# A change to a kernel

A Trainium2 kernel in raw Bass. Each change is traced through the code before it is run; then its result is given, and at the end why.

## The inputs

From the reference program:

~~~python
D_MODEL = 1024
BATCH = 1
SEQ = 256
DEPTH = 1
N_MIXERS = 3
N_LAYERS_A = len(range(0, DEPTH, N_MIXERS))
N_LAYERS_B = len(range(1, DEPTH, N_MIXERS))
N_LAYERS_C = len(range(2, DEPTH, N_MIXERS))
RMS_EPS = 1e-6
N_MOD = 6
FFN_HIDDEN = -(-8 * D_MODEL // (3 * 256)) * 256
NSA_HEAD_DIM = 64
NSA_HEADS = D_MODEL // NSA_HEAD_DIM
NSA_KV_GROUPS = 4
NSA_HEADS_PER_GROUP = NSA_HEADS // NSA_KV_GROUPS
CMP_LEN = 32
CMP_STRIDE = 16
CMP_HIDDEN = 2 * NSA_HEAD_DIM
SEL_LEN = 64
SEL_TOPK = 16
WINDOW = 512
NSA_Q_BLOCK = SEL_LEN
NSA_SCALE = NSA_HEAD_DIM ** -0.5
SEL_BIG = 1e9
NSA_IN = NSA_HEADS * NSA_HEAD_DIM + 6 * NSA_KV_GROUPS * NSA_HEAD_DIM + 3 * NSA_HEADS
RWKV_HEAD_DIM = 64
RWKV_HEADS = D_MODEL // RWKV_HEAD_DIM
DECAY_LORA = 64
AAA_LORA = 64
GATE_LORA = 128
RWKV_GN_EPS = 64e-5
POOL_WINDOWS = (2, 4, 8, 16)
POOL_GROUPS = len(POOL_WINDOWS)
POOL_GROUP_DIM = D_MODEL // POOL_GROUPS
kernel_name = "hybrid_nsa_rwkv7_pool_adaln_trunk"
~~~

The reference program's inputs, by name, type and shape:

~~~text
x: float32 [1, 256, 1024]
c: float32 [1, 1024]
ada_w: float32 [1, 1024, 6144]
ada_b: float32 [1, 6144]
norm_mix_w: float32 [1, 1024]
norm_ffn_w: float32 [1, 1024]
ffn_w_gate: float32 [1, 1024, 2816]
ffn_w_up: float32 [1, 1024, 2816]
ffn_w_down: float32 [1, 2816, 1024]
nsa_w_in: float32 [1, 1024, 2608]
nsa_cmp_pos: float32 [1, 2, 32, 64]
nsa_cmp_w1: float32 [1, 2, 2048, 128]
nsa_cmp_w2: float32 [1, 2, 128, 64]
nsa_qk_norm: float32 [1, 4, 64]
nsa_w_out: float32 [1, 1024, 1024]
rwkv_mu: float32 [0, 6, 1024]
rwkv_w_rkv: float32 [0, 3, 1024, 1024]
rwkv_w0: float32 [0, 1024]
rwkv_wd_a: float32 [0, 1024, 64]
rwkv_wd_b: float32 [0, 64, 1024]
rwkv_a0: float32 [0, 1024]
rwkv_wa_a: float32 [0, 1024, 64]
rwkv_wa_b: float32 [0, 64, 1024]
rwkv_wg_a: float32 [0, 1024, 128]
rwkv_wg_b: float32 [0, 128, 1024]
rwkv_k_k: float32 [0, 1024]
rwkv_k_a: float32 [0, 1024]
rwkv_r_k: float32 [0, 16, 64]
rwkv_ln_w: float32 [0, 1024]
rwkv_ln_b: float32 [0, 1024]
rwkv_w_out: float32 [0, 1024, 1024]
pool_w: float32 [0, 4, 256, 256]
pool_b: float32 [0, 1024]
pool_scale: float32 [0, 1024]
~~~

## The kernel

This version passes the check below. Parts that the changes do not touch are left out, as marked.

~~~python
from contextlib import ExitStack
import concourse.bass as bass
from concourse import mybir
F32 = mybir.dt.float32
F32R = mybir.dt.float32r
ALU = mybir.AluOpType
ACT = mybir.ActivationFunctionType
AX_X = mybir.AxisListType.X
P = 128
MASKED = 1e30
HUGE = 3e38
EPS = 1e-6
GELU_C = 0.7978845608028654
GELU_A = 0.044715
def spread(ap, axis, n):
    ap = ap.unsqueeze(axis)
    shape = list(ap.shape)
    shape[axis] = n
    return ap.to_broadcast(shape)
def trunk_kernel(nc, x, c, ada_w, ada_b, norm_mix_w, norm_ffn_w, w_gate, w_up, w_down,
                 w_in, cmp_pos, cmp_w1, cmp_w2, qk_norm, w_out, out):
    _, SEQ, D = x.shape
    F = w_gate.shape[2]
    DK = qk_norm.shape[2]
    H = w_out.shape[1] // DK
    G = (w_in.shape[2] - H * DK - 3 * H) // (6 * DK)
    HG = H // G
    L = cmp_pos.shape[2]
    STRIDE = L // 2
    NC = (SEQ - L) // STRIDE + 1
    TT = SEQ // P
    KD = D // P
    NP = G // 2
    QD, KV = H * DK, G * DK
    NB = D // 512
    NJ = F // 256
    SCALE = float(DK) ** -0.5
    assert TT == 2 and KD == 8 and NP == 2 and DK == 64 and HG == 4 and L == 32 and F == NJ * 256
    HALF = 1024
    NRAW, NRING = 3, 6
    START = {"c": 0, "s": 4, "w": 8, "gates": 12, "q0": 14, "q1": 18, "out": 22}
    FFN0 = START["out"] + KD
    COLUMN = {"q0": 0, "q1": NP * HG * DK, "c": QD, "s": QD + 2 * KV, "w": QD + 4 * KV, "gates": QD + 6 * KV}
    NAT = {("s", 0): 0, ("s", 1): 1, ("w", 0): 2, ("w", 1): 3, ("q0", 0): 4, ("q0", 1): 5, ("q1", 0): 6, ("q1", 1): 7}
    ROOT = {use: n for n, use in enumerate(
        ["x", ("s", 0), ("s", 1), ("w", 0), ("w", 1), "kc", ("q0", 0), ("q0", 1), ("q1", 0), ("q1", 1),
         ("x2", 0), ("x2", 1)])}
    FIRST_BLOCK = ["G0", "U0", "G1", "U1", "D0"]
    BLOCK = ["G0", "U0", "D1", "G1", "U1", "D0"]
    def half_at(j, what):
        if isinstance(j, int) and j == 0:
            return FFN0 + FIRST_BLOCK.index(what)
        return FFN0 + 5 + 6 * (j - 1) + (0 if isinstance(j, int) and j == NJ else BLOCK.index(what))
    def slot_of(j, what):
        if isinstance(j, int):
            return half_at(j, what) % NRING
        return (FFN0 + 5 + BLOCK.index(what)) % NRING
    STEPS = [(pr, tt, i) for pr in range(NP) for tt in range(TT) for i in range(HG)]
    NS = len(STEPS)
    LAG = 3
    Q1_STEP = 7
    Q1_AT = {0: 2, 1: 3}
    LATE_BEHIND = {}
    for n, q in zip(range(START["s"], START["gates"]), ((0,), (1, 2), (3,), (4, 5), (6,), (7, 8), (9,), (10,))):
        LATE_BEHIND[n] = q
    for n, q in zip(range(START["q0"], START["q1"]), ((11, 12), (13,), (14,), (15,))):
        LATE_BEHIND[n] = q
    LATE_STEP = {m: range(16 + 2 * (m - 7), 18 + 2 * (m - 7)) for m in range(7, 15)}
    order = [("c", tt, kv) for tt in range(TT) for kv in range(2)]
    order += [("hid",), ("gates",), ("k", 0), ("k", 1), ("cw2",), ("kc",), ("q", 0, 0), ("q", 0, 1), ("cs", 0, 0), ("cs", 0, 1)]
    for m in range(NS + LAG):
        if m == Q1_STEP:
            order += [("q", 1, 0), ("q", 1, 1)]
        if m == NS // 2:
            order += [("cs", 1, 0), ("cs", 1, 1)]
        if m >= LAG:
            pr, tt, i = STEPS[m - LAG]
            order += [("p", m - LAG, b) for b in range(tt + 1)]
            if i == HG - 1:
                order += [("pc", pr, tt, a) for a in range(2)]
    order += [("gm", 0), ("gm", 1), ("shf",), ("scf",), ("gf", 0), ("gf", 1)]
    T_AT = {use: n for n, use in enumerate(order)}
    with ExitStack() as ctx:
        def sem(name):
            return ctx.enter_context(nc.semaphore(name))
        base = (nc.sbuf_base + 31) // 32 * 32
        here = [base]
        def sized(shape):
            n = 4
            for s in shape[1:]:
                n *= s
            return (n + 31) // 32 * 32
        def at(name, shape, offset, dt=F32):
            return nc.alloc_sbuf_tensor_at(name, shape, dt, offset=offset)
        def sb(name, shape, dt=F32):
            offset = here[0]
            here[0] += sized(shape)
            return at(name, shape, offset, dt)
        def region(nbytes):
            offset = here[0]
            here[0] += nbytes
            return offset
# ... lines 103 to 112 left out
        W_MIX, W_FFN, SC_MIX, SH_MIX, SC_FFN, SH_FFN, C_IN, C_ACT = range(8)
        cols = sb("cols", [P, 8, KD])
        c_rep = sb("c_rep", [P, KD, 32])
        rows = sb("rows", [P, 2, 512])
        ada_bias = sb("ada_bias", [P, 512])
# ... lines 118 to 120 left out
        cw2 = sb("cw2", [P, 2, DK])
        qk_col = sb("qk_col", [P, 4])
        pos_col = sb("pos_col", [P, 2, STRIDE])
        norm_nat = sb("norm_nat", [8, 2, P])
        gates = sb("gates", [P, TT, 3 * H])
# ... lines 126 to 129 left out
        qk_nat = sb("qk_nat", [4, 2, DK])
        pos_nat = sb("pos_nat", [2 * STRIDE, 2, DK])
# ... lines 132 to 163 left out
        NLATE = (4, 3)
# ... lines 165 to 178 left out
        bank = [ctx.enter_context(nc.psum_tensor(f"bank{i}", [P, 512], F32)) for i in range(8)]
        x_in = [sem(f"x_in{t}") for t in range(TT)]
        c_in, norm_in, qk_in, pos_in, cw2_in, cw1_in = (sem(n) for n in ("c_in", "norm_in", "qk_in", "pos_in", "cw2_in", "cw1_in"))
        bias_in = [sem(f"bias_in{g}") for g in range(3)]
# ... lines 183 to 198 left out
        copied, squared, scaled = sem("copied"), sem("squared"), sem("scaled")
        gates_ready = sem("gates_ready")
        t_filled, t_drained = sem("t_filled"), sem("t_drained")
# ... lines 202 to 210 left out
        def unit_of(n):
            return n // 2
        def raw_half(n, width=HALF):
            return raw[:, unit_of(n) % NRAW, (n % 2) * width:(n % 2 + 1) * width]
        def raw_ffn(what):
            slot = (START["out"] + KD) // 2 % NRAW + "GUD".index(what[0])
            f = int(what[1])
            if what[0] == "D":
                return raw[:, slot % NRAW, f * HALF:(f + 1) * HALF]
            return raw[:, slot % NRAW, :].rearrange("p (k n) -> p k n", n=256)[:, :, f * P:(f + 1) * P]
        def split_parts(tensor, slot, what):
            v = tensor[:, slot, :]
            return v if what[0] == "D" else v.rearrange("p (k n) -> p k n", n=P)
        def ffn_unit(j, what):
            return (FFN0 // 2) + 3 * j + "GUD".index(what[0])
        def owner(j, what):
            return j - 1 if what == "D1" else j
        def width_of(n):
            return KD // 2 * 3 * H if START["gates"] <= n < START["q0"] else HALF
        block = ctx.enter_context(nc.Block())
        @block.sync
        def _(sp):
            for t in range(TT):
                sp.dma_start(x_sb[:, t, :], x[0, t * P:(t + 1) * P, :]).then_inc(x_in[t], 16)
            ada_v = ada_w[0].rearrange("(p k) n -> p k n", k=KD)
            def load(u, src, cols_of=2 * HALF, shape=None):
                dst = raw[:, u % NRAW, 0:cols_of]
                if shape:
                    dst = dst.rearrange("p (k n) -> p k n", n=shape)
                sp.dma_start(dst, src).then_inc(raw_in[u % NRAW], 16)
            def free(u):
                if u >= NRAW:
                    sp.wait_ge(lo_done, 2 * (u - NRAW) + 2)
            for k in range(KD):
                sp.dma_start(ada_e[k][:], ada_v[:, k, 0:2048].rearrange("p (j n) -> p j n", j=4)).then_inc(ada_in[k], 16)
            w_in_v = w_in[0].rearrange("(k p) n -> p k n", p=P)
            def load_in(name, part):
                u = START[name] // 2 + part
                free(u)
                if name == "gates":
                    load(u, w_in_v[:, :, COLUMN[name]:COLUMN[name] + 3 * H], KD * 3 * H, 3 * H)
                else:
                    load(u, w_in_v[:, 4 * part:4 * part + 4, COLUMN[name]:COLUMN[name] + 512], shape=512)
            def load_out(part):
                u = START["out"] // 2 + part
                free(u)
                pr, i = part // 2, 2 * (part % 2)
                v = w_out[0].rearrange("(r a i d) n -> r a d i n", r=NP, a=2, i=HG)
                for a in range(2):
                    sp.dma_start(raw[64 * a:64 * a + 64, u % NRAW, :].rearrange("p (i n) -> p i n", i=2),
                                 v[pr, a, :, i:i + 2, :]).then_inc(raw_in[u % NRAW], 8 * 2)
            def load_late(q):
                g, h, k = q // 16, q // 8 % 2, q % 8
                n, slot = q % 16, q % 16 % NLATE[g]
                if n >= NLATE[g]:
                    sp.wait_ge(late_used, q - NLATE[g] + 1)
                elif g == 0:
                    sp.wait_ge(h_ready, 4)
                else:
                    sp.wait_ge(used, START["out"])
                src = ada_v[:, k, 2048 * (g + 1):2048 * (g + 2)].rearrange("p (j n) -> p j n", j=4)[:, :, 256 * h:256 * h + 256]
                sp.dma_start(ada_l[g][slot][:], src).then_inc(late_in[g][slot], 16)
            for part in range(2):
                load_in("c", part)
            load_in("s", 0)
            w1_v = cmp_w1[0].rearrange("v (a l d) f -> v a d l f", a=2, l=STRIDE)
            sp.wait_ge(ada_used, KD)
            for kv in range(2):
                for a in range(2):
                    sp.dma_start(cw1[64 * a:64 * a + 64, kv, :, :], w1_v[kv, a]).then_inc(cw1_in, 16)
            for q in range(2):
                load_late(q)
# ... lines 283 to 303 left out
            def load_ffn(j, what):
                if isinstance(j, int) and j == 0:
                    free(FFN0 // 2 + "GUD".index(what))
                else:
                    last = {"G": (j - 1, "G1"), "U": (j - 1, "U1"), "D": (j, "D1")}[what]
                    if isinstance(j, int) and j == 1 and what != "D":
                        sp.wait_ge(lo_done, half_at(0, last[1]) + 1)
                    else:
                        jj, w = last
                        sp.wait_ge(lo_done, FFN0 + 5 + 6 * (jj - 1) + BLOCK.index(w) + 1)
                slot = (FFN0 // 2 + "GUD".index(what)) % NRAW
                if what == "D":
# ... lines 316 to 334 left out
            for tt in range(TT):
                for nb in range(NB):
                    sp.wait_ge(out_ready, tt * NB + nb + 1)
                    sp.dma_start(out[0, tt * P:(tt + 1) * P, nb * 512:nb * 512 + 512],
                                 out_sb[:, tt, nb * 512:nb * 512 + 512]).then_inc(out_done, 16)
            sp.wait_ge(out_done, 16 * TT * NB)
        @block.gpsimd
        def _(gp):
            g = nc.gpsimd
            n_pool = [0]
            def link(ins):
                n_pool[0] += 1
                ins.then_inc(pool, 1)
                gp.wait_ge(pool, n_pool[0])
# ... lines 349 to 351 left out
            g.affine_select(out=ident[:], in_=ident[:], compare_op=ALU.not_equal, fill=1.0, base=0,
                            pattern=[[-1, P]], channel_multiplier=1).then_inc(consts, 1)
            def root(use, n, parts=P):
                k = ROOT[use]
                gp.wait_ge(var_ready, k + 1)
                g.tensor_tensor(roots[0:parts, k, 0:n], sums[0:parts, k, 0:n], minus_half[0:parts, 0:n], ALU.pow).then_inc(root_ready, 1)
# ... lines 358 to 391 left out
            root(("q0", 1), 2 * HG)
            def normalise(m):
                n = P * (STEPS[m][1] + 1)
                gp.wait_ge(weight_ready, m + 1)
                for ab in range(4):
                    last = g.tensor_scalar(prob[:, m % 4, ab, 0:n], prob[:, m % 4, ab, 0:n], weight[:, m % 4, ab:ab + 1], 1.0,
                                           ALU.mult, ALU.mult)
                last.then_inc(p_ready, 1)
            for m in range(NS):
                if m == 5:
                    root(("q1", 0), 2 * HG)
                    root(("q1", 1), 2 * HG)
                normalise(m)
            root(("x2", 0), 1)
            root(("x2", 1), 1)
        @block.scalar
        def _(act):
            s = nc.scalar
            act.dma_start(cols[:, C_IN, :], c[0].rearrange("(p k) -> p k", k=KD)).then_inc(c_in, 16)
            act.dma_start(norm_nat[:, 0, :], norm_mix_w[0].rearrange("(k p) -> k p", p=P)).then_inc(norm_in, 16)
            act.dma_start(norm_nat[:, 1, :], norm_ffn_w[0].rearrange("(k p) -> k p", p=P)).then_inc(norm_in, 16)
            for a in range(2):
                act.dma_start(qk_nat[:, a, :], qk_norm[0]).then_inc(qk_in, 16)
            for kv in range(2):
                act.dma_start(pos_nat[STRIDE * kv:STRIDE * (kv + 1), :, :],
                              cmp_pos[0, kv].rearrange("(a l) d -> l a d", a=2)).then_inc(pos_in, 16)
            act.dma_start(cw2[:], cmp_w2[0].rearrange("v f d -> f v d")).then_inc(cw2_in, 16)
            def load_bias(gr):
                for j in range(4):
                    b = 4 * gr + j
                    act.dma_start(ada_bias[32 * j:32 * j + 32, :],
                                  ada_b[0:1, 512 * b:512 * b + 512].to_broadcast([32, 512])).then_inc(bias_in[gr], 16)
            load_bias(0)
            act.wait_ge(c_in, 16)
            s.activation(cols[:, C_ACT, :], cols[:, C_IN, :], ACT.Tanh, scale=0.5).then_inc(c_tanh, 1)
            n_own = [0]
            def hi(n):
                w = width_of(n)
                act.wait_ge(raw_in[unit_of(n) % NRAW], raw_target(n))
                if n >= NRING:
                    act.wait_ge(used, n - NRING + 1)
                s.activation(w_hi[:, n % NRING, 0:w], raw_half(n, w), ACT.Copy).then_inc(hi_done, 1)
            def raw_target(n):
                u = unit_of(n)
                return 16 * sum(2 if START["out"] // 2 <= v < FFN0 // 2 else 1 for v in range(u % NRAW, u + 1, NRAW))
            def hi_ffn(j, what):
                o = owner(j, what)
                slot = (FFN0 // 2 + "GUD".index(what[0])) % NRAW
                act.wait_ge(raw_in[slot], ffn_target(slot, o))
                n = half_at(j, what)
                act.wait_ge(used, n - NRING + 1)
                r = slot_of(j, what)
                s.activation(split_parts(w_hi, r, what), raw_ffn(what), ACT.Copy).then_inc(hi_done, 1)
            def ffn_target(slot, o):
                before = 16 * sum(2 if START["out"] // 2 <= v < FFN0 // 2 else 1 for v in range(slot, FFN0 // 2, NRAW))
                return before + 16 * (o + 1)
            DONE = {name: START[name] + (2 if name == "gates" else 4) for name in START}
            PREV = dict(zip(list(NAT)[2:], list(NAT)))
            def square(name, tt, bk, width):
                act.wait_ge(used, DONE[name])
                if (name, tt) in PREV:
                    act.wait_ge(var_ready, ROOT[PREV[name, tt]] + 1)
                s.activation(sq[:, NAT[name, tt] % 2, 0:width], bank[bk][:, 0:width], ACT.Square).then_inc(squared, 1)
            def keys(name, tt, bk, br):
                square(name, tt, bk, KV)
                s.activation(v_nat[:, tt, br, :], bank[bk][:, KV:2 * KV], ACT.Copy).then_inc(copied, 1)
# ... lines 458 to 484 left out
            for n in range(12, 15):
                hi(n)
            act.wait_ge(t_filled, T_AT["hid",] + 1)
            hid = bank[4 + T_AT["hid",] % 2][:, 0:128].rearrange("p (v n) -> p v n", v=2)[:, :, 0:G * NC]
            s.activation(gel_t[:], hid, ACT.Square).then_inc(gel_sq, 1)
            for n in range(15, 16):
                hi(n)
# ... lines 492 to 495 left out
            hi(16)
            act.wait_ge(used, DONE["gates"])
            s.activation(gates_t[:], bank[6][0:3 * H, 0:SEQ], ACT.Tanh, scale=0.5).then_inc(gates_done, 1)
            for n in range(17, 20):
                hi(n)
            act.wait_ge(t_filled, T_AT["cw2",] + 1)
            kcb = bank[4 + T_AT["cw2",] % 2]
            s.activation(kc_nat[:, 0, :], kcb[0:G * NC, 0:DK], ACT.Square, accum_out=sums[0:G * NC, ROOT["kc"], 1:2]).then_inc(kc_sum, 1)
            for n in range(20, 22):
                hi(n)
# ... lines 506 to 508 left out
            load_bias(2)
            def c_exp(pr):
                act.wait_ge(cs_ready, pr + 1)
                s.activation(cprob[:, pr], cprob[:, pr], ACT.Exp, scale=-1.0).then_inc(ce_ready, 1)
            def exps(m):
                n = P * (STEPS[m][1] + 1)
                for ab in range(4):
                    act.wait_ge(max_ready, 4 * m + ab + 1)
                    v = prob[:, m % 4, ab, 0:n]
                    s.activation(v, v, ACT.Exp, bias=negmax[:, m % 4, ab:ab + 1], scale=-1.0,
                                 accum_out=den[:, m % 4, ab:ab + 1]).then_inc(exp_ready, 1)
            def o_part(v):
                pr, tt = v // TT, v % TT
                act.wait_ge(pv_done, v + 1)
                s.activation(o_hi[:, tt, HG * pr:HG * pr + HG, :], bank[6][:, :].rearrange("p (i n) -> p i n", i=HG),
                             ACT.Copy).then_inc(ohi_ready, 1)
            c_exp(0)
            ahead = {0: 22, 1: 23, 2: 24, 4: 25, 5: 26, 6: 27}
            for m in range(NS + LAG):
                if m == NS // 2:
                    c_exp(1)
                if m < NS:
                    exps(m)
                if m in ahead:
                    hi(ahead[m])
                if m == 4:
                    for tt in range(TT):
                        square("q1", tt, 6 + tt, 512)
                if m > LAG and (m - LAG) % HG == 0:
                    o_part((m - LAG) // HG - 1)
            o_part(NP * TT - 1)
            for n in (28, 29):
                hi(n)
            for what in FIRST_BLOCK[0:3]:
                hi_ffn(0, what)
# ... lines 544 to 565 left out
            def act_gate(j, f):
                act.wait_ge(used, half_at(j, f"U{f}") + 1)
                s.activation(th[:, f, :], bank[4 + f][:, 0:256], ACT.Tanh, scale=0.5).then_inc(th_ready, 1)
                act.wait_ge(act_ready, 2 * j + f + 1)
                s.activation(act_hi[:, f, :], act_f[:, f, :], ACT.Copy).then_inc(ahi_ready, 1)
# ... lines 571 to 575 left out
            def act_block(j):
                for what in ("G1", "U1", "D0"):
                    hi_ffn(j, what)
                act_gate(j, 0)
                for what in ("G0", "U0"):
                    hi_ffn(j + 1, what)
                act_gate(j, 1)
                hi_ffn(j + 1, "D1")
# ... lines 584 to 592 left out
        def _(ve):
            v = nc.vector
            n_dve = [0]
            def link(ins):
                n_dve[0] += 1
                ins.then_inc(dve, 1)
                ve.wait_ge(dve, n_dve[0])
            def mean_eps(use, n, size, parts=P):
                v.tensor_scalar(sums[0:parts, ROOT[use], 0:n], sums[0:parts, ROOT[use], 0:n], 1.0 / size, EPS,
                                ALU.mult, ALU.add).then_inc(var_ready, 1)
# ... lines 603 to 609 left out
            link(v.tensor_tensor(cols[:, C_ACT, :], cols[:, C_ACT, :], cols[:, C_IN, :], ALU.mult))
            v.tensor_copy(c_rep[:], spread(cols[:, C_ACT, :], 2, 32)).then_inc(c_ready, 1)
            ve.wait_ge(root_ready, ROOT["x"] + 1)
            for t in range(TT):
# ... lines 614 to 619 left out
            link(v.tensor_copy(pos_col[:], pb[:, 32:64].rearrange("p (a k) -> p a k", a=2)))
            def lo(n):
                w = width_of(n)
                ve.wait_ge(hi_done, n + 1)
                v.tensor_tensor(w_lo[:, n % NRING, 0:w], raw_half(n, w), w_hi[:, n % NRING, 0:w].bitcast(F32), ALU.subtract).then_inc(lo_done, 1)
            def lo_ffn(j, what):
                ve.wait_ge(hi_done, half_at(j, what) + 1)
                r = slot_of(j, what)
                v.tensor_tensor(split_parts(w_lo, r, what), raw_ffn(what), split_parts(w_hi, r, what).bitcast(F32),
                                ALU.subtract).then_inc(lo_done, 1)
            def rows_of(gr, bk):
                ve.wait_ge(ada_used, KD) if gr == 0 else ve.wait_ge(late_used, 16 * gr)
                ve.wait_ge(bias_in[gr], 64)
                v.tensor_tensor(rows[:, gr % 2, :], bank[bk][:, :], ada_bias[:], ALU.add).then_inc(rows_ready, 1)
            def columns_in(b, j0):
                return b[:, :].rearrange("p (q j r) -> p j q r", q=4, j=4)[:, j0:j0 + 2, :, 0]
            def as_rows(c):
                return cols[:, c, :].rearrange("p (j q) -> p j q", q=4)
# ... lines 638 to 642 left out
            def modulate(i):
                for k in (2 * i, 2 * i + 1):
                    last = v.tensor_scalar(h_f[:, k, :], bank[i][:, (k % 2) * 256:(k % 2) * 256 + 256],
                                           cols[:, SC_MIX, k:k + 1], cols[:, SH_MIX, k:k + 1], ALU.mult, ALU.add)
                last.then_inc(hf_ready, 1)
            def h_rest(i):
                ve.wait_ge(hhi_ready, i + 1)
                v.tensor_tensor(h_lo[:, 2 * i:2 * i + 2, :], h_f[:, 2 * i:2 * i + 2, :], h_hi[:, 2 * i:2 * i + 2, :].bitcast(F32),
                                ALU.subtract).then_inc(h_ready, 1)
            modulate(0)
            h_rest(0)
            lo(0)
            modulate(2)
            h_rest(1)
            h_rest(2)
            lo(1)
            h_rest(3)
            for n in range(2, 7):
                lo(n)
            def t_bank(*use):
                ve.wait_ge(t_filled, T_AT[use] + 1)
                return bank[4 + T_AT[use] % 2]
            def drained(*use, ins):
                ins.then_inc(t_drained, 1)
            def spread_blocks(tt, kv):
                b = t_bank("c", tt, kv)
                for a in range(2):
                    first = (0, 1)[a] if tt == 0 else 0
                    n = (8, 7)[a] if tt == 0 else (7, 8)[a]
                    at_n = 8 * tt + first - a
                    src = b[64 * a:64 * a + 64, :].rearrange("p (g n l) -> p g l n", g=G, l=STRIDE)
                    dst = blocks[64 * a:64 * a + 64, kv].rearrange("p l (g n) -> p g l n", g=G)
                    for g in range(G):
                        last = v.tensor_tensor(dst[:, g, :, at_n:at_n + n], src[:, g, :, first:first + n],
                                               spread(pos_col[64 * a:64 * a + 64, kv, :], 2, n), ALU.add)
                drained("c", tt, kv, ins=last)
            def head_sums(name, tt, heads):
                k = NAT[name, tt]
                ve.wait_ge(squared, k + 1)
                link(v.tensor_reduce(sums[:, ROOT[name, tt], 0:heads], sq[:, k % 2, 0:heads * DK].rearrange("p (h d) -> p h d", d=DK), AX_X, ALU.add))
                v.tensor_scalar(sums[:, ROOT[name, tt], 0:heads], sums[:, ROOT[name, tt], 0:heads], 1.0 / DK, EPS,
                                ALU.mult, ALU.add).then_inc(var_ready, 1)
            def head_scale(name, tt, dst, bk, heads):
                ve.wait_ge(root_ready, ROOT[name, tt] + 1)
                if name[0] != "q":
                    ve.wait_ge(copied, NAT[name, tt] + 3)
                r = roots[:, ROOT[name, tt], 0:heads]
                if name[0] == "q":
                    v.tensor_tensor(dst.rearrange("p (i a d) -> p a i d", a=2, d=DK), bank[bk][:, :].rearrange("p (a i d) -> p a i d", a=2, d=DK),
                                    spread(r.rearrange("p (a i) -> p a i", a=2), 3, DK), ALU.mult).then_inc(scaled, 1)
                else:
                    v.tensor_tensor(dst.rearrange("p (h d) -> p h d", d=DK), bank[bk][:, 0:heads * DK].rearrange("p (h d) -> p h d", d=DK),
                                    spread(r, 2, DK), ALU.mult).then_inc(scaled, 1)
# ... lines 696 to 709 left out
            link(v.tensor_scalar(gel_t[:], gel_t[:], GELU_A, 1.0, ALU.mult, ALU.add))
            v.tensor_tensor(gel_t[:], gel_t[:], hid, ALU.mult).then_inc(gel_in, 1)
            lo(15)
            ve.wait_ge(gel_tanh, 1)
            link(v.tensor_scalar(gel_t[:], gel_t[:], 0.5, 0.5, ALU.mult, ALU.add))
            v.tensor_tensor(gel[:], gel_t[:], hid, ALU.mult).then_inc(t_drained, 1)
            for tt in range(TT):
                head_sums("w", tt, G)
# ... lines 718 to 720 left out
            b = t_bank("gates")
            v.tensor_scalar(gates[:], b[:, 0:TT * 3 * H].rearrange("p (t n) -> p t n", t=TT), 0.5, 0.5, ALU.mult, ALU.add).then_inc(t_drained, 1)
            for tt in range(TT):
                b = t_bank("k", tt)
# ... lines 725 to 733 left out
            v.tensor_scalar(sums[0:G * NC, ROOT["kc"], 0:1], sums[0:G * NC, ROOT["kc"], 1:2], 1.0 / DK, EPS,
                            ALU.mult, ALU.add).then_inc(var_ready, 1)
            ve.wait_ge(root_ready, ROOT["kc"] + 1)
            for a in range(2):
                last = v.tensor_scalar(kc_nat[:, a, :], b[0:G * NC, 0:DK], roots[0:G * NC, ROOT["kc"], 0:1], None, ALU.mult)
# ... lines 739 to 741 left out
            def queries(pr):
                for tt in range(TT):
                    b = t_bank("q", pr, tt)
                    v.tensor_scalar(qT[:, pr, tt], b[:, :].rearrange("p (i n) -> p i n", i=HG), qk_col[:, 0:1], None, ALU.mult).then_inc(t_drained, 1)
# ... lines 746 to 748 left out
            b = t_bank("kc")
            v.tensor_scalar(kcT[:], b[:, 0:G * NC], qk_col[:, 1:2], None, ALU.mult).then_inc(t_drained, 1)
            for tt in range(TT):
                head_scale("q0", tt, q_nat[:, tt, :], tt, 2 * HG)
            queries(0)
            ve.wait_ge(bias_ready, 1)
            def c_scores(pr):
                cp = cprob[:, pr]
                for a in range(2):
                    b = t_bank("cs", pr, a)
                    last = v.tensor_tensor(cp[:, a * TT * HG:(a + 1) * TT * HG, :], b[:, 0:TT * HG * NC].rearrange("p (t n) -> p t n", n=NC),
                                           cbias[:, pr, a], ALU.add)
                    last.then_inc(t_drained, 1)
                ve.wait_ge(t_drained, T_AT["cs", pr, 1] + 1)
                link(v.tensor_reduce(cstat[:, 0, :], cp, AX_X, ALU.min))
                v.tensor_tensor(cp, cp, spread(cstat[:, 0, :], 2, NC), ALU.subtract).then_inc(cs_ready, 1)
            def c_weights(pr):
                cp = cprob[:, pr]
                ve.wait_ge(ce_ready, pr + 1)
                for a in range(2):
                    last = v.tensor_tensor(cp[:, a * TT * HG:(a + 1) * TT * HG, :], cp[:, a * TT * HG:(a + 1) * TT * HG, :], cmask[:], ALU.mult)
                link(last)
                link(v.tensor_reduce(cstat[:, 1, :], cp, AX_X, ALU.add))
                link(v.tensor_scalar(cstat[:, 1, :], cstat[:, 1, :], 1e-30, None, ALU.max))
                link(v.reciprocal(cstat[:, 2, :], cstat[:, 1, :]))
                for a in range(2):
                    h0 = (2 * pr + a) * HG
                    last = v.tensor_tensor(cstat[:, 3, a * TT * HG:(a + 1) * TT * HG].rearrange("p (t i) -> p t i", t=TT),
                                           cstat[:, 2, a * TT * HG:(a + 1) * TT * HG].rearrange("p (t i) -> p t i", t=TT),
                                           gates[:, :, h0:h0 + HG], ALU.mult)
                link(last)
                v.tensor_tensor(cp, cp, spread(cstat[:, 3, :], 2, NC), ALU.mult).then_inc(cp_ready, 1)
            def maxima(m):
                pr, tt, i = STEPS[m]
                n = P * (tt + 1)
                ve.wait_ge(s_ready, m + 1)
                if m >= 4:
                    ve.wait_ge(t_filled, T_AT["p", m - 4, STEPS[m - 4][1]] + 1)
                for a in range(2):
                    h = (2 * pr + a) * HG + i
                    for br in range(2):
                        v.tensor_tensor_reduce(prob[:, m % 4, 2 * a + br, 0:n], bank[2 * (m % 2) + a][:, br * n:(br + 1) * n],
                                               bias[:, h, 2 * P - n:2 * P], 1.0, HUGE, ALU.add, ALU.min,
                                               negmax[:, m % 4, 2 * a + br:2 * a + br + 1]).then_inc(max_ready, 1)
            def weights(m):
                pr, tt, i = STEPS[m]
                ve.wait_ge(exp_ready, 4 * m + 4)
                link(v.reciprocal(recip[:, m % 4, :], den[:, m % 4, :]))
                gt = gates[:, tt, H:3 * H].rearrange("p (b r a i) -> p r i a b", b=2, r=NP, a=2)[:, pr, i]
                v.tensor_tensor(weight[:, m % 4, :].rearrange("p (a b) -> p a b", a=2), recip[:, m % 4, :].rearrange("p (a b) -> p a b", a=2),
                                gt, ALU.mult).then_inc(weight_ready, 1)
            def take_p(m):
                pr, tt, i = STEPS[m]
                if pr > 0 and i == 0:
                    ve.wait_ge(pv_done, tt + 1)
                if tt == 0:
                    b = t_bank("p", m, 0)
                    v.tensor_copy(pt[0][:, :, :, 0, i * P:(i + 1) * P], b[:, :].rearrange("p (a b n) -> p a b n", a=2, b=2)).then_inc(t_drained, 1)
                else:
                    for a in range(2):
                        b = t_bank("p", m, a)
                        v.tensor_copy(pt[1][:, a, :, :, i * P:(i + 1) * P], b[:, :].rearrange("p (b k n) -> p b k n", b=2, k=2)).then_inc(t_drained, 1)
            def take_pc(pr, tt):
                if pr * TT + tt > 0:
                    ve.wait_ge(pv_done, pr * TT + tt)
                for a in range(2):
                    b = t_bank("pc", pr, tt, a)
                    v.tensor_copy(pcT[:, a, :], b[0:NC, :]).then_inc(t_drained, 1)
            def o_rest(n):
                pr, tt = n // TT, n % TT
                ve.wait_ge(ohi_ready, n + 1)
                v.tensor_tensor(o_lo[:, tt, HG * pr:HG * pr + HG, :], bank[6][:, :].rearrange("p (i n) -> p i n", i=HG),
                                o_hi[:, tt, HG * pr:HG * pr + HG, :].bitcast(F32), ALU.subtract).then_inc(o_ready, 1)
            c_scores(0)
            ahead = {0: 22, 1: 23, 2: 24, 4: 25, 5: 26, 6: 27}
            for m in range(NS + LAG):
                if m == Q1_STEP:
                    queries(1)
                if m == NS // 2:
                    c_scores(1)
                if m < NS:
                    maxima(m)
                if m == Q1_STEP - 1:
                    for tt in range(TT):
                        head_scale("q1", tt, q_nat[:, tt, :], 6 + tt, 2 * HG)
                if m in (0, NS // 2):
                    c_weights(0 if m == 0 else 1)
                if 1 <= m <= NS:
                    weights(m - 1)
                if m == 5:
                    for tt in range(TT):
                        head_sums("q1", tt, 2 * HG)
                if m in ahead:
                    lo(ahead[m])
                if m >= LAG:
                    pr, tt, i = STEPS[m - LAG]
                    take_p(m - LAG)
                    if i == HG - 1:
                        take_pc(pr, tt)
                if m > LAG and (m - LAG) % HG == 0:
                    o_rest((m - LAG) // HG - 1)
                if m == 15:
                    rows_of(2, 7)
            o_rest(NP * TT - 1)
            for n in (28, 29):
                lo(n)
            for nb in range(NB):
                b = t_bank("gm", nb)
                v.tensor_copy(gm_b[:, nb * 512:nb * 512 + 512], b[:, :]).then_inc(t_drained, 1)
            v.tensor_copy(as_rows(SH_FFN), columns_in(t_bank("shf"), 2)).then_inc(t_drained, 1)
            v.scalar_tensor_tensor(out=as_rows(SC_FFN), in0=columns_in(t_bank("scf"), 0), scalar=1.0, in1=as_rows(W_FFN),
                                   op0=ALU.add, op1=ALU.mult).then_inc(t_drained, 1)
            for what in FIRST_BLOCK[0:3]:
                lo_ffn(0, what)
            for tt in range(TT):
                if tt == 1:
                    for what in FIRST_BLOCK[3:]:
                        lo_ffn(0, what)
                ve.wait_ge(y_done, 1) if tt == 0 else ve.wait_ge(used, FFN0)
                for nb in range(NB):
                    link(v.tensor_tensor(mixed[:, nb, :], bank[tt * NB + nb][:, :], gm_b[:, nb * 512:nb * 512 + 512], ALU.mult))
# ... lines 870 to 888 left out
            def dve_gate(j, f):
                ve.wait_ge(th_ready, 2 * j + f + 1)
                v.scalar_tensor_tensor(out=sg[:, f, :], in0=th[:, f, :], scalar=1.0, in1=bank[4 + f][:, 0:256],
                                       op0=ALU.add, op1=ALU.mult).then_inc(dve, 1)
                ve.wait_ge(dve, n_dve[0] + 2 * j + f + 1)
                v.scalar_tensor_tensor(out=act_f[:, f, :], in0=sg[:, f, :], scalar=0.5, in1=bank[4 + f][:, 256:512],
                                       op0=ALU.mult, op1=ALU.mult).then_inc(act_ready, 1)
                ve.wait_ge(ahi_ready, 2 * j + f + 1)
                v.tensor_tensor(act_lo[:, f, :], act_f[:, f, :], act_hi[:, f, :].bitcast(F32), ALU.subtract).then_inc(a_ready, 1)
# ... lines 898 to 902 left out
            def dve_block(j):
                for what in ("G1", "U1", "D0"):
                    lo_ffn(j, what)
                dve_gate(j, 0)
                for what in ("G0", "U0"):
                    lo_ffn(j + 1, what)
                dve_gate(j, 1)
                lo_ffn(j + 1, "D1")
# ... lines 911 to 930 left out
        def _(pe):
            t = nc.tensor
            def mm3(dst, l_hi, l_lo, r_hi, r_lo, start, stop):
                t.matmul(dst, l_hi, r_hi, start=start, stop=False, skip_group_check=True)
                t.matmul(dst, l_hi, r_lo, start=False, stop=False, skip_group_check=True)
                return t.matmul(dst, l_lo, r_hi, start=False, stop=stop, skip_group_check=True)
# ... lines 937 to 958 left out
            def turn_rows(b, gr):
                for q in range(4):
                    last = t.transpose(b[:, q * P:(q + 1) * P], rows[:, gr % 2, q * P:(q + 1) * P], ident[:, :])
                return last
            pe.wait_ge(rows_ready, 1)
            turn_rows(bank[5], 0).then_inc(mix_cols, 1)
            def late(q):
                g, h, k = q // 16, q // 8 % 2, q % 8
                slot = q % 16 % NLATE[g]
                pe.wait_ge(late_in[g][slot], 16 * (q % 16 // NLATE[g] + 1))
                for j in range(4):
                    last = t.matmul(bank[7][32 * j:32 * j + 32, 256 * h:256 * h + 256], c_rep[:, k, :], ada_l[g][slot][:, j, :],
                                    start=(k == 0), stop=(k == KD - 1))
                last.then_inc(late_used, 1)
# ... lines 973 to 986 left out
            def t_bank(*use):
                n = T_AT[use]
                if n >= 2:
                    pe.wait_ge(t_drained, n - 1)
                return bank[4 + n % 2]
            def turn_kv(tt, kv):
                pe.wait_ge(copied, tt + 1)
                b = t_bank("c", tt, kv)
                for g in range(G):
                    last = t.transpose(b[:, g * P:(g + 1) * P], kcv[:, tt, kv * G + g].rearrange("p a d -> p (a d)"), ident[:, :])
                last.then_inc(t_filled, 1)
            def hidden(kv):
                if kv == 0:
                    t_bank("hid")
                    pe.wait_ge(cw1_in, 64)
                    pe.wait_ge(t_drained, T_AT["c", 1, 1] + 1)
                b = bank[4 + T_AT["hid",] % 2]
                for l in range(STRIDE):
                    last = t.matmul(b[:, kv * 64:kv * 64 + G * NC], cw1[:, kv, l, :], blocks[:, kv, l, :], start=(l == 0), stop=(l == STRIDE - 1))
                if kv:
                    last.then_inc(t_filled, 1)
            def turn_k(tt):
                pe.wait_ge(scaled, 3 + tt)
                b = t_bank("k", tt)
                for br in range(2):
                    for pr in range(NP):
                        last = t.transpose(b[:, (br * NP + pr) * P:(br * NP + pr + 1) * P], k_nat[:, tt, br, pr * P:(pr + 1) * P], ident[:, :])
                last.then_inc(t_filled, 1)
# ... lines 1015 to 1035 left out
            for hh in range(4):
# ... lines 1037 to 1045 left out
                if hh == 2:
                    pe.wait_ge(t_drained, T_AT["hid",] + 1)
                    pe.wait_ge(cw2_in, 16)
                    b = t_bank("cw2")
                    t.matmul(b[0:G * NC, 0:DK], gel[:, 0, :], cw2[:, 0, :], start=True, stop=True)
# ... lines 1051 to 1054 left out
            for hh in range(2):
                project("q1", (6, 7), hh)
                if hh == 0:
                    pe.wait_ge(t_drained, T_AT["cw2",] + 1)
                    b = t_bank("kc")
                    t.transpose(b[:, 0:G * NC], kc_nat[:].rearrange("p a d -> p (a d)"), ident[0:G * NC, 0:G * NC]).then_inc(t_filled, 1)
            def queries(pr):
                for tt in range(TT):
                    b = t_bank("q", pr, tt)
                    pe.wait_ge(scaled, 5 + 2 * pr + tt)
                    for i in range(HG):
                        last = t.transpose(b[:, i * P:(i + 1) * P], q_nat[:, tt, i * P:(i + 1) * P], ident[:, :])
                    last.then_inc(t_filled, 1)
            def c_scores(pr):
                for a in range(2):
                    b = t_bank("cs", pr, a)
                    pe.wait_ge(t_drained, T_AT["q", pr, 1] + 1)
                    for tt in range(TT):
                        for i in range(HG):
                            gc = (2 * pr + a) * NC
                            o = (tt * HG + i) * NC
                            last = t.matmul(b[:, o:o + NC], qT[64 * a:64 * a + 64, pr, tt, i, :], kcT[64 * a:64 * a + 64, gc:gc + NC],
                                            start=True, stop=True)
                    last.then_inc(t_filled, 1)
            def scores(m):
                pr, tt, i = STEPS[m]
                n = P * (tt + 1)
                if m >= 2:
                    pe.wait_ge(max_ready, 4 * (m - 1))
                for a in range(2):
                    last = t.matmul(bank[2 * (m % 2) + a][:, 0:2 * n].rearrange("p (b n) -> p b n", b=2), qT[64 * a:64 * a + 64, pr, tt, i, :],
                                    kT[64 * a:64 * a + 64, pr, :, 0:n], start=True, stop=True)
                last.then_inc(s_ready, 1)
            def turn(m):
                pr, tt, i = STEPS[m]
                pe.wait_ge(p_ready, m + 1)
                for bk in range(tt + 1):
                    b = t_bank("p", m, bk)
                    for q in range(4):
                        ab, kt = (q, 0) if tt == 0 else (2 * bk + q // 2, q % 2)
                        last = t.transpose(b[:, q * P:(q + 1) * P], prob[:, m % 4, ab, kt * P:(kt + 1) * P], ident[:, :])
                    last.then_inc(t_filled, 1)
            def turn_c(pr, tt):
                pe.wait_ge(cp_ready, pr + 1)
                for a in range(2):
                    b = t_bank("pc", pr, tt, a)
                    for i in range(HG):
                        last = t.transpose(b[0:NC, i * P:(i + 1) * P], cprob[:, pr, (a * TT + tt) * HG + i, :], ident[:, :])
                    last.then_inc(t_filled, 1)
            def values(pr, tt):
# ... lines 1105 to 1107 left out
                else:
                    pe.wait_ge(o_ready, n)
                pe.wait_ge(t_drained, T_AT["pc", pr, tt, 1] + 1)
                for br in range(2):
                    for kt in range(tt + 1):
# ... lines 1113 to 1124 left out
                    for nb in range(NB):
                        w = slice(nb * 512, nb * 512 + 512)
                        last = mm3(bank[tt * NB + nb][:, :], o_hi[:, tt, ck, :], o_lo[:, tt, ck, :], w_hi[:, n % NRING, w], w_lo[:, n % NRING, w],
                                   ck == 0, ck == KD - 1)
                if 1 in tiles:
                    last.then_inc(used, 1)
                elif ck == KD - 1:
                    last.then_inc(y_done, 1)
            queries(0)
            c_scores(0)
            for m in range(NS + LAG):
                if m == Q1_STEP:
                    queries(1)
                if m == NS // 2:
                    c_scores(1)
                if m == 0:
                    pe.wait_ge(scaled, 6)
                    pe.wait_ge(copied, 6)
                if m < NS:
                    scores(m)
                if m == NS:
                    pe.wait_ge(max_ready, 4 * NS)
                if m >= NS:
                    attention_out(m - NS, range(TT))
# ... lines 1149 to 1171 left out
            for i in range(4):
                tt, half = i // 2, i % 2
                pe.wait_ge(xn2_act if half else xn2_ready, tt + 1)
                if i == 0:
                    pe.wait_ge(t_drained, T_AT["scf",] + 1)
                for k in range(4):
                    last = t.transpose(bank[4 + i][:, k * P:(k + 1) * P], xn[:, tt, (4 * half + k) * P:(4 * half + k + 1) * P], ident[:, :])
                last.then_inc(xn2T, 1)
            def gate_up(j, what):
                f = int(what[1])
                r = slot_of(j, what)
                pe.wait_ge(lo_done, half_at(j, what) + 1)
                col = 0 if what[0] == "G" else 256
                w = [tensor[:, r, :].rearrange("p (k n) -> p k n", n=P) for tensor in (w_hi, w_lo)]
                for k in range(KD):
                    last = mm3(bank[4 + f][:, col:col + SEQ], w[0][:, k, :], w[1][:, k, :], h_hi[:, k, :], h_lo[:, k, :], k == 0, k == KD - 1)
                last.then_inc(used, 1)
# ... lines 1189 to 1201 left out
            def up_block(j, first=False):
                for what in (FIRST_BLOCK if first else BLOCK):
                    if what[0] == "D":
                        down(j, what, first=first)
                    else:
                        if what[0] == "G":
                            if not first:
                                pe.wait_ge(act_ready, 2 * j + int(what[1]) - 1)
                        gate_up(j, what)
# ... lines 1211 to 1220 left out
_INS = ["x", "c", "ada_w", "ada_b", "norm_mix_w", "norm_ffn_w", "ffn_w_gate", "ffn_w_up", "ffn_w_down",
        "nsa_w_in", "nsa_cmp_pos", "nsa_cmp_w1", "nsa_cmp_w2", "nsa_qk_norm", "nsa_w_out"]
def kernel(**inputs):
# ... lines 1224 to 1229 left out
    for name in _INS:
        a = _np.ascontiguousarray(inputs[name])
        arrays[f"in_{name}"] = a
        args.append(nc.dram_tensor(f"in_{name}", a.shape, _mybir.dt.from_np(a.dtype), kind="ExternalInput").ap())
    args.append(nc.dram_tensor("out_0", inputs["x"].shape, _mybir.dt.float32, kind="ExternalOutput").ap())
# ... lines 1235 to 1238 left out
~~~

## The check

Each version is built for the chip and then run in the instruction-level simulator with its race detector on. The run must end, and the outputs must be finite and agree with the reference within bounds. A version can fail by a data race, a semaphore race, a deadlock, NaN or inf, wrong values, a read of memory that it has not written, or a refusal by the build. The simulator fills memory that was never written with NaN and refuses most reads of bytes that still belong to an earlier tile.

## Change 1, to the kernel above

~~~diff
--- before.py
+++ after.py
@@ -58,21 +58,22 @@
     STEPS = [(pr, tt, i) for pr in range(NP) for tt in range(TT) for i in range(HG)]
     NS = len(STEPS)
     LAG = 3
-    Q1_STEP = 7
+    Q1_STEP = 6
     Q1_AT = {0: 2, 1: 3}
+    C_STEP = (1, NS // 2 + 1)
     LATE_BEHIND = {}
     for n, q in zip(range(START["s"], START["gates"]), ((0,), (1, 2), (3,), (4, 5), (6,), (7, 8), (9,), (10,))):
         LATE_BEHIND[n] = q
     for n, q in zip(range(START["q0"], START["q1"]), ((11, 12), (13,), (14,), (15,))):
         LATE_BEHIND[n] = q
-    LATE_STEP = {m: range(16 + 2 * (m - 7), 18 + 2 * (m - 7)) for m in range(7, 15)}
+    LATE_STEP = {m: range(16 + 2 * (m - 6), 18 + 2 * (m - 6)) for m in range(6, 14)}
     order = [("c", tt, kv) for tt in range(TT) for kv in range(2)]
-    order += [("hid",), ("gates",), ("k", 0), ("k", 1), ("cw2",), ("kc",), ("q", 0, 0), ("q", 0, 1), ("cs", 0, 0), ("cs", 0, 1)]
+    order += [("hid",), ("gates",), ("k", 0), ("k", 1), ("cw2",), ("kc",), ("q", 0, 0), ("q", 0, 1)]
     for m in range(NS + LAG):
         if m == Q1_STEP:
             order += [("q", 1, 0), ("q", 1, 1)]
-        if m == NS // 2:
-            order += [("cs", 1, 0), ("cs", 1, 1)]
+        if m in C_STEP:
+            order += [("cs", C_STEP.index(m), a) for a in range(2)]
         if m >= LAG:
             pr, tt, i = STEPS[m - LAG]
             order += [("p", m - LAG, b) for b in range(tt + 1)]
@@ -230,6 +231,7 @@
         block = ctx.enter_context(nc.Block())
         @block.sync
         def _(sp):
+            sp.dma_start(cols[:, C_IN, :], c[0].rearrange("(p k) -> p k", k=KD)).then_inc(c_in, 16)
             for t in range(TT):
                 sp.dma_start(x_sb[:, t, :], x[0, t * P:(t + 1) * P, :]).then_inc(x_in[t], 16)
             ada_v = ada_w[0].rearrange("(p k) n -> p k n", k=KD)
@@ -241,7 +243,22 @@
             def free(u):
                 if u >= NRAW:
                     sp.wait_ge(lo_done, 2 * (u - NRAW) + 2)
+            def small_loads(k):
+                if k == 0:
+                    for a, w in enumerate((norm_mix_w, norm_ffn_w)):
+                        sp.dma_start(norm_nat[:, a, :], w[0].rearrange("(k p) -> k p", p=P)).then_inc(norm_in, 16)
+                    for a in range(2):
+                        sp.dma_start(qk_nat[:, a, :], qk_norm[0]).then_inc(qk_in, 16)
+                    for kv in range(2):
+                        sp.dma_start(pos_nat[STRIDE * kv:STRIDE * (kv + 1), :, :],
+                                     cmp_pos[0, kv].rearrange("(a l) d -> l a d", a=2)).then_inc(pos_in, 16)
+                if k == 1:
+                    for j in range(4):
+                        sp.dma_start(ada_bias[32 * j:32 * j + 32, :],
+                                     ada_b[0:1, 512 * j:512 * j + 512].to_broadcast([32, 512])).then_inc(bias_in[0], 16)
+                    sp.dma_start(cw2[:], cmp_w2[0].rearrange("v f d -> f v d")).then_inc(cw2_in, 16)
             for k in range(KD):
+                small_loads(k)
                 sp.dma_start(ada_e[k][:], ada_v[:, k, 0:2048].rearrange("p (j n) -> p j n", j=4)).then_inc(ada_in[k], 16)
             w_in_v = w_in[0].rearrange("(k p) n -> p k n", p=P)
             def load_in(name, part):
@@ -398,30 +415,19 @@
                                            ALU.mult, ALU.mult)
                 last.then_inc(p_ready, 1)
             for m in range(NS):
-                if m == 5:
-                    root(("q1", 0), 2 * HG)
-                    root(("q1", 1), 2 * HG)
+                if m in (3, 4):
+                    root(("q1", m - 3), 2 * HG)
                 normalise(m)
             root(("x2", 0), 1)
             root(("x2", 1), 1)
         @block.scalar
         def _(act):
             s = nc.scalar
-            act.dma_start(cols[:, C_IN, :], c[0].rearrange("(p k) -> p k", k=KD)).then_inc(c_in, 16)
-            act.dma_start(norm_nat[:, 0, :], norm_mix_w[0].rearrange("(k p) -> k p", p=P)).then_inc(norm_in, 16)
-            act.dma_start(norm_nat[:, 1, :], norm_ffn_w[0].rearrange("(k p) -> k p", p=P)).then_inc(norm_in, 16)
-            for a in range(2):
-                act.dma_start(qk_nat[:, a, :], qk_norm[0]).then_inc(qk_in, 16)
-            for kv in range(2):
-                act.dma_start(pos_nat[STRIDE * kv:STRIDE * (kv + 1), :, :],
-                              cmp_pos[0, kv].rearrange("(a l) d -> l a d", a=2)).then_inc(pos_in, 16)
-            act.dma_start(cw2[:], cmp_w2[0].rearrange("v f d -> f v d")).then_inc(cw2_in, 16)
             def load_bias(gr):
                 for j in range(4):
                     b = 4 * gr + j
                     act.dma_start(ada_bias[32 * j:32 * j + 32, :],
                                   ada_b[0:1, 512 * b:512 * b + 512].to_broadcast([32, 512])).then_inc(bias_in[gr], 16)
-            load_bias(0)
             act.wait_ge(c_in, 16)
             s.activation(cols[:, C_ACT, :], cols[:, C_IN, :], ACT.Tanh, scale=0.5).then_inc(c_tanh, 1)
             n_own = [0]
@@ -522,16 +528,15 @@
                 act.wait_ge(pv_done, v + 1)
                 s.activation(o_hi[:, tt, HG * pr:HG * pr + HG, :], bank[6][:, :].rearrange("p (i n) -> p i n", i=HG),
                              ACT.Copy).then_inc(ohi_ready, 1)
-            c_exp(0)
             ahead = {0: 22, 1: 23, 2: 24, 4: 25, 5: 26, 6: 27}
             for m in range(NS + LAG):
-                if m == NS // 2:
-                    c_exp(1)
                 if m < NS:
                     exps(m)
+                if m in C_STEP:
+                    c_exp(C_STEP.index(m))
                 if m in ahead:
                     hi(ahead[m])
-                if m == 4:
+                if m == 2:
                     for tt in range(TT):
                         square("q1", tt, 6 + tt, 512)
                 if m > LAG and (m - LAG) % HG == 0:
@@ -650,8 +655,8 @@
                 v.tensor_tensor(h_lo[:, 2 * i:2 * i + 2, :], h_f[:, 2 * i:2 * i + 2, :], h_hi[:, 2 * i:2 * i + 2, :].bitcast(F32),
                                 ALU.subtract).then_inc(h_ready, 1)
             modulate(0)
+            lo(0)
             h_rest(0)
-            lo(0)
             modulate(2)
             h_rest(1)
             h_rest(2)
@@ -819,27 +824,25 @@
                 ve.wait_ge(ohi_ready, n + 1)
                 v.tensor_tensor(o_lo[:, tt, HG * pr:HG * pr + HG, :], bank[6][:, :].rearrange("p (i n) -> p i n", i=HG),
                                 o_hi[:, tt, HG * pr:HG * pr + HG, :].bitcast(F32), ALU.subtract).then_inc(o_ready, 1)
-            c_scores(0)
             ahead = {0: 22, 1: 23, 2: 24, 4: 25, 5: 26, 6: 27}
             for m in range(NS + LAG):
                 if m == Q1_STEP:
                     queries(1)
-                if m == NS // 2:
-                    c_scores(1)
                 if m < NS:
                     maxima(m)
+                if m in C_STEP:
+                    c_scores(C_STEP.index(m))
                 if m == Q1_STEP - 1:
                     for tt in range(TT):
                         head_scale("q1", tt, q_nat[:, tt, :], 6 + tt, 2 * HG)
-                if m in (0, NS // 2):
-                    c_weights(0 if m == 0 else 1)
+                if m - 1 in C_STEP:
+                    c_weights(C_STEP.index(m - 1))
                 if 1 <= m <= NS:
                     weights(m - 1)
-                if m == 5:
-                    for tt in range(TT):
-                        head_sums("q1", tt, 2 * HG)
-                if m in ahead:
-                    lo(ahead[m])
+                if m in (2, 3):
+                    head_sums("q1", m - 2, 2 * HG)
+                if m - 1 in ahead:
+                    lo(ahead[m - 1])
                 if m >= LAG:
                     pr, tt, i = STEPS[m - LAG]
                     take_p(m - LAG)
@@ -847,7 +850,7 @@
                         take_pc(pr, tt)
                 if m > LAG and (m - LAG) % HG == 0:
                     o_rest((m - LAG) // HG - 1)
-                if m == 15:
+                if m == 14:
                     rows_of(2, 7)
             o_rest(NP * TT - 1)
             for n in (28, 29):
@@ -1131,12 +1134,11 @@
                 elif ck == KD - 1:
                     last.then_inc(y_done, 1)
             queries(0)
-            c_scores(0)
             for m in range(NS + LAG):
                 if m == Q1_STEP:
                     queries(1)
-                if m == NS // 2:
-                    c_scores(1)
+                if m in C_STEP:
+                    c_scores(C_STEP.index(m))
                 if m == 0:
                     pe.wait_ge(scaled, 6)
                     pe.wait_ge(copied, 6)
~~~

### Trace

1. The hunks, in order.
 - Constants and `order`: `Q1_STEP` 7 to 6, `C_STEP = (1, 9)`, `LATE_STEP` now m = 6..13, and `("cs", ...)` placed inside the loop. This touches `T_AT`, banks 4/5, `t_filled`, `t_drained`.
 - Sync: `c` is loaded first, then `small_loads` (norm, qk, pos, bias group 0, `cw2`); semaphores `c_in`, `norm_in`, `qk_in`, `pos_in`, `bias_in[0]`, `cw2_in`.
 - GpSimd: the `q1` roots move to m = 3 and 4.
 - Scalar: the moved DMAs are removed; `c_exp` moves to m = 1 and 9 after `exps`; `square("q1")` to m = 2.
 - Vector: `lo(0)` goes before `h_rest(0)`; `c_scores` to m = 1, 9; `c_weights` to m = 2, 10; `head_sums("q1")` to m = 2, 3; `lo(22..27)` one step later; `rows_of(2, 7)` to m = 14.
 - Tensor: `c_scores(0)` before the loop is removed; it now runs at m = 1, and `c_scores(1)` at m = 9.

2. `order` numbers: c 0-3, hid 4, gates 5, k 6-7, cw2 8, kc 9, q(0,0) 10, q(0,1) 11. At m = 1, cs(0,·) takes 12 and 13; the first "p" comes at m = 3 with 14. So the early indices do not move. Within a step the printed Tensor and Vector orders are queries, cs, then p, pc. At m = 6: q(1,·), p(3,0), pc(0,0,·). At m = 9: cs(1,·), then p(6,·). The Vector calls `queries(1)`, `c_scores`, `take_p`, `take_pc` follow the same sequence.

3. Moved loads. Each target keeps its increments: `bias_in[0]` gets 4 x 16 = 64, matching `ve.wait_ge(bias_in[gr], 64)`; `cw2_in` gets 16. Do any of them wait behind something? They precede the `ada_e` loads and no wait stands in front of them on that queue. `act.wait_ge(c_in, 16)` remains before the Tanh. First use of each destination, no earlier reader: nothing wrong here. `small_loads` makes only legal DRAM-to-SBUF copies.

4. `q1` chain. ACT m = 2: `exps(2)`, `hi(24)`, then `square` waits `used >= 22` and var_ready 7, then 8. Vector m = 2 and 3: `head_sums` waits squared 7 and 8, giving var_ready 9 and 10. GpSimd: the root before `normalise(3)` needs 9; the root before `normalise(4)` needs 10. `normalise(3)` needs weight_ready 4, which is `weights(3)` at Vector m = 4. Vector m = 5, `head_scale("q1")`, waits root_ready 10. Does Vector m = 4 need anything later? `take_p(1)` needs `normalise(1)`, which is earlier on GpSimd. No cycle. Its write to `q_nat` follows the `t_filled` 12 wait of `queries(0)`, so the old transposes have read it.

5. Banks 6 and 7. Tensor m = 6 starts with `queries(1)`, waiting `pe.wait_ge(scaled, 5 + 2 * pr + tt)`, i.e. 7 and 8, so `head_scale` has read both banks before `late(16)` or `values` can be issued afterwards. The placement of the `late` call in the loop is among the left-out lines. `rows_of(2, 7)` at m = 14 waits `late_used >= 32`; q = 31 belongs to m = 13. That agrees.

6. `lo` one step later: lo(22) at m = 1 waits hi_done 23, set at ACT m = 0; lo(27) at m = 7 follows hi(27) at m = 6. `load_out(3)` needs lo_done 24, from lo(23) at m = 2, and hi(28) comes after the loop. How the sync queue interleaves late and out loads is left out, so nothing rests on it. `lo(0)` before `h_rest(0)` needs only hi(0), which has no `used` wait; the surrounding Scalar order is left out.

7. Compressed scores. Vector m = 1: `maxima(1)`, then `c_scores(0)` waits t_filled 13, 14; Tensor issues these before `scores(1)`. ACT `c_exp(0)` follows `exps(1)`; Vector `c_weights(0)` at m = 2 waits ce_ready 1. `turn_c(0, 0)` is needed only about m = 6, the step `order` gives it. At m = 9 the same shape holds, with cp_ready 2 at Vector m = 10 against pc(1,0) at m = 14. No circular wait.

8. Waits that leave with the removed Tensor block. The old `c_scores(0)` stood before `scores(0)` and contained `pe.wait_ge(t_drained, T_AT["q", pr, 1] + 1)`, i.e. t_drained >= 12. Does anything else order the Vector writes of `qT[:, 0]` before `scores(0)`? The new Tensor sequence is `queries(0)`, then m = 0: `pe.wait_ge(scaled, 6)`, `pe.wait_ge(copied, 6)`, `scores(0)`.
 - `queries(0)`, tt = 0: n = 10 waits t_drained >= 9.
 - tt = 1: n = 11 waits t_drained >= 10, which is only the "kc" drain.
 - `scores(0)` has no `max_ready` wait because `if m >= 2` is false.
 - `scaled` 6 says that `q_nat` was written by `head_scale("q0", 1)`; `copied` comes from Scalar copies.
 The writer is Vector: `v.tensor_scalar(qT[:, pr, tt], ...).then_inc(t_drained, 1)`, the eleventh drain for tt = 0, issued after t_filled 11. The reader is the matmul on `qT[64 * a:64 * a + 64, 0, 0, 0, :]`. No wait on Tensor requires drain 11.

9. Can another path supply it? Tensor's last transposes, those of q(0,1), need `scaled` 6; both `head_scale("q0")` calls precede `queries(0)` in Vector program order, so `scaled` says nothing of the drain. The engines run unsynchronised except through semaphores, as the Trainium skill's architecture page states. The pair is therefore unordered on every schedule: Vector may still be copying the transposed queries while Tensor reads them. `c_scores(0)` at m = 1 brings the t_drained 12 wait, one step too late.

10. The same question for pr = 1: `scores(8)` now precedes `c_scores(1)` at m = 9. It waits `max_ready >= 28`, whose last increments come from `maxima(6)`, issued after `queries(1)` on Vector. Further, the pc(0,0,0) fill sits two places after q(1,1) and its `t_bank` waits the drain of q(1,1). That read is ordered; only the first use is bare.

11. Ranking. The unordered write and read of `qT[:, 0, 0]` at `scores(0)` is met at the first attention step, and no printed line closes it. It could also surface as a refused read of bytes not yet written through `qT` if Tensor reaches `qT` before its first write, but two accesses with nothing between them are exactly what the race detector reports. No deadlock or semaphore fault was found in the printed lines. The forecast is a data race on `qT`.

Verdict before the run: it fails with a data race (chance of passing: 5 in 100).

### Result

The version failed with a data race.

~~~text
RaceCondition: Single-core race (core 0)
WRITE(qT_91) without proper synchronization with prior op READ(qT_91) which is PE instruction #433, but this WRITE is only synchronized with PE instructions through #428.
Prior Instruction I-2494 :  PE Matmult wait:S[copied]>=6 out=[dt.float32@bank0_set:[[512, 128], [1, 256]]] in=[dt.float32@kT_86_set:[[1024, 64], [256, 2], [1, 128]], dt.float32@qT_91_set:[[2048, 64], [1, 128]]] start_tensor_calc=True stop_tensor_calc=True tile_size=(64, 128) tile_position=(0, 0) 
Current Instruction I-1324 : DVE TensorScalarPtr wait:S[t_filled]>=11 out=[dt.float32@qT_91_set:[[2048, 128], [1, 512]]] in=[dt.float32@bank4_set:[[512, 128], [1, 512]], dt.float32@qk_col_66_set:[[4, 128], [1, 1]]] op0=AluOpType.mult reverse0=False op1=AluOpType.bypass reverse1=False apply_transpose=False is_tensor_scalar_addr=False is_scalar_tensor_tensor=False is_tensor_tensor_scan=False negate_second_output=False  update:S[t_drained]++1
~~~

## Trying a fix

Step 8 found it: #433 is the first matmul of `scores(0)`, waiting `copied` 6; I-1324 is the Vector write of `qT[:, 0, 0]`, tied by `t_filled` 11 only through #428. Tensor needs the removed `t_drained` 12 wait again; m = 0 keeps compressed scores at m = 1.

~~~diff
--- before.py
+++ after.py
@@ -1143,4 +1143,5 @@
                     pe.wait_ge(scaled, 6)
                     pe.wait_ge(copied, 6)
+                    pe.wait_ge(t_drained, T_AT["q", 0, 1] + 1)
                 if m < NS:
                     scores(m)
~~~

Drain 12 follows both `qT` writes of pair 0, so steps 0 to 7 read finished queries. Vector needs only `t_filled` 12 for it, and Tensor's `queries(0)` gives that before the wait, so no cycle arises. `scores(8)` is already covered by `max_ready` 28. What remains is a fault the first one hid: the earlier `late` steps, bank 7 and the left-out order around `lo(0)`. The printed counts agree. Chance of passing: 86 in 100.

The patched version passed the check.

The pass confirms the cure with compressed scores still at m = 1; it was not run on a chip. Drain 11 would do for `scores(0)`, so 12 waits for one drain more than that call needs, as the original did. "the removed `t_drained` 12 wait" is inexact: it moved to m = 1, where it is now redundant. "What remains is a fault" names only a risk; the check found none. Where `late` runs is left out, so that part was a guess.

## Why change 1 failed

The rule, from the code and the Trainium skill's architecture page: engines run in parallel, and only a semaphore wait orders one engine's read after another's write. Before the change, `c_scores(0)` ahead of the loop supplied that wait for the `scores` calls of pair 0, steps 0 to 7, although it stands in the code of the compressed scores. A chip could be harmed too, since no semaphore holds the matmul back from stale or half-written queries (not run).

The trace in hindsight. The forecast of the trace was right. Step 8 decided it, and step 9 closed the `scaled` route. Step 3 is false where it says of the moved loads "They precede the `ada_e` loads": those at k == 0 do, but the bias and `cw2` loads at k == 1 are issued after `ada_e[0]`; the finding does not depend on it. Step 2 is false where it calls Tensor's order of "p" and "pc" printed: Tensor's calls of `turn` and `turn_c` in the loop are among the left-out lines. Steps 5 and 6 state that they lean on left-out lines; step 10's `turn_c` fill also relies on the unprinted place of that call, though `max_ready` 28 from `maxima(6)` alone already follows `queries(1)`. The result settles that the simulator's schedule performed the read first, and in the patched version the check found no second fault.

To carry over. When a block is moved later in one engine's stream, list the waits inside it and check, for each instruction that now runs before it, whether one of those waits was its only order after another engine's write of what it reads, or after another engine's read or write of what it writes.
